# A change to a kernel

A Trainium2 kernel in raw Bass. Each change is traced through the code before it is run; then its result is given, and at the end why.

## The inputs

From the reference program:

~~~python
D_MODEL = 1024
BATCH = 1
SEQ = 256
DEPTH = 1
DEC_BATCH = 8
DEC_SEQ = 1
PAST_LEN = 1024
PAGE_SIZE = 128
HEAD_DIM = 64
NSA_HEADS = 8
NSA_GROUPS = 2
NSA_HPG = NSA_HEADS // NSA_GROUPS
CMP_BLK = 32
CMP_STRIDE = 16
SEL_BLK = 64
N_SEL = 16
WINDOW = 512
MOBA_HEADS = 8
MOBA_BLK = 256
MOBA_TOPK = 3
N_BUCKETS = 32
MAX_DISTANCE = 1024
PEER_HEADS = 8
PEER_N_KEYS = 128
PEER_HALF = 128
PEER_TOPK = 16
N_EXPERTS = PEER_N_KEYS * PEER_N_KEYS
NSA_QB = 64
MOBA_QB = 16
PEER_BLK = 256
DN_ALPHA = (2 * DEPTH) ** 0.25
DN_BETA = (8 * DEPTH) ** -0.25
LN_EPS = 1e-5
NEG = -1e30
SPLIT_SIZES = (NSA_HEADS * HEAD_DIM, 4 * NSA_GROUPS * HEAD_DIM, 2 * NSA_GROUPS * HEAD_DIM,
               3 * NSA_HEADS, MOBA_HEADS * HEAD_DIM, 2 * MOBA_HEADS * HEAD_DIM, 2 * D_MODEL)
N_IN = sum(SPLIT_SIZES)
kernel_name = 'hybrid_nsa_moba_peer_step'
_drawn_inputs = setup_inputs
def setup_inputs(seed: int = 0) -> dict:
    key = jax.random.key(seed)
    ks = jax.random.split(key, 24)
    f32 = jnp.float32
    n_pages = PAST_LEN // PAGE_SIZE
    n_pool = (DEC_BATCH * n_pages * 5) // 4
    win_len = min(WINDOW, PAST_LEN)
    def nrm(k, shape, scale):
        return jax.random.normal(k, shape, f32) * scale
    page_table = jax.random.permutation(ks[5], n_pool)[:DEC_BATCH * n_pages].reshape(DEC_BATCH, n_pages).astype(jnp.int32)
    return {
        'x_prompt': nrm(ks[0], (BATCH, SEQ, D_MODEL), 1.0),
        'x_sample': nrm(ks[1], (DEC_BATCH, DEC_SEQ, D_MODEL), 1.0),
        'cache_nsa': nrm(ks[2], (DEPTH, n_pool, PAGE_SIZE, 4, NSA_GROUPS, HEAD_DIM), 1.0),
        'cache_moba': nrm(ks[3], (DEPTH, n_pool, PAGE_SIZE, 2, MOBA_HEADS, HEAD_DIM), 1.0),
        'state_nsa_win': nrm(ks[4], (DEPTH, DEC_BATCH, win_len, 2, NSA_GROUPS, HEAD_DIM), 1.0),
        'page_table': page_table,
        'w_in': nrm(ks[6], (DEPTH, D_MODEL, N_IN), D_MODEL ** -0.5),
        'nsa_cmp_pe': nrm(ks[7], (DEPTH, 2, CMP_BLK, HEAD_DIM), 0.02),
        'nsa_cmp_w': nrm(ks[8], (DEPTH, 2, CMP_BLK, HEAD_DIM, HEAD_DIM), (CMP_BLK * HEAD_DIM) ** -0.5),
        'w_branch_a': nrm(ks[9], (DEPTH, NSA_HEADS * HEAD_DIM, D_MODEL), (NSA_HEADS * HEAD_DIM) ** -0.5),
        'w_branch_b': nrm(ks[10], (DEPTH, MOBA_HEADS * HEAD_DIM, D_MODEL), (MOBA_HEADS * HEAD_DIM) ** -0.5),
        'w_out': nrm(ks[11], (DEPTH, D_MODEL, D_MODEL), DN_BETA * D_MODEL ** -0.5),
        'ln1_g': 1.0 + nrm(ks[12], (DEPTH, D_MODEL), 0.02),
        'ln1_b': nrm(ks[13], (DEPTH, D_MODEL), 0.02),
        'peer_wq': nrm(ks[14], (DEPTH, D_MODEL, PEER_HEADS * 2 * PEER_HALF), D_MODEL ** -0.5),
        'peer_keys': nrm(ks[15], (DEPTH, PEER_HEADS, 2, PEER_N_KEYS, PEER_HALF), PEER_HALF ** -0.5),
        'peer_u': nrm(ks[16], (DEPTH, N_EXPERTS, D_MODEL), D_MODEL ** -0.5),
        'peer_v': nrm(ks[17], (DEPTH, N_EXPERTS, D_MODEL), DN_BETA),
        'ln2_g': 1.0 + nrm(ks[18], (DEPTH, D_MODEL), 0.02),
        'ln2_b': nrm(ks[19], (DEPTH, D_MODEL), 0.02),
        'rel_bias': nrm(ks[20], (N_BUCKETS, NSA_HEADS + MOBA_HEADS), 0.5),
    }
def setup_inputs(seed=0):
    import zlib
    import numpy as np
    out = dict(_drawn_inputs(seed))
    spreads = {}
    factors = {'nsa_cmp_pe': 3.829, 'ln2_g': 2.91, 'ln2_b': 2.842}
    for name, (base, spread) in spreads.items():
        noise = np.random.default_rng([zlib.crc32(name.encode()), seed]).standard_normal(out[name].shape)
        drawn = base * np.exp(spread * noise) if base else spread * noise
        out[name] = jnp.asarray(drawn.astype(out[name].dtype))
    for name, factor in factors.items():
        out[name] = (out[name] * factor).astype(out[name].dtype)
    return out
~~~

## The kernel

This version passes the check below. Parts that the changes do not touch are left out, as marked.

~~~python
import math
from contextlib import ExitStack
import concourse.bass as bass
from concourse import mybir
F32 = mybir.dt.float32
U32 = mybir.dt.uint32
I32 = mybir.dt.int32
ALU = mybir.AluOpType
ACT = mybir.ActivationFunctionType
AXX = mybir.AxisListType.X
P = 128
D = 1024
KD = D // P
TP = 256
NB = 8
T = TP + NB
HD = 64
# ... lines 18 to 20 left out
NPG = PAST // PAGE
# ... lines 22 to 25 left out
ALPHA = 2.0 ** 0.25
EPS = 1e-5
ROWS = NB * 8
TOPK = 16
NH = 8
T_QA, T_QB, T_KC, T_VC, T_KS, T_VS, T_KW, T_VW, T_KB, T_VB, T_GATE, T_MRG = 0, 4, 8, 9, 10, 11, 12, 13, 14, 18, 22, 23
NT_IN = T_MRG + 16
KV0 = T_KC
NKV = T_GATE - T_KC
W_CONV = T_MRG
W_MRG = W_CONV + 2
W_BRANCH = W_MRG + 16
W_OUT = W_BRANCH + 8
W_Q = W_OUT + 8
NW = W_Q + 16
RING = 8
PGRING = 3
PGW = 640
STRIP = 32
STRIPS = P // STRIP
UNROLL = 2
GROUPS = 8
SHIFTS = 16
HEAD_T = 2
SLOTS = 8
# ... lines 51 to 57 stand in the diff
C_HM = C_MASKC + 2
C_GSUM = C_HM + 8
C_SELB = C_GSUM + ROWS
# ... lines 61 to 68 left out
C_HMM = C_KRED + 8
C_SELM = C_HMM + 8
NCONST = C_SELM + 8
# ... lines 72 to 77 stand in the diff
        slots.append(slot)
        before.append(last.get(slot))
        last[slot] = n
# ... lines 81 to 83 left out
W_SLOT, W_BEFORE, W_LOADS = ring_slots()
# ... lines 85 to 89 left out
ROWS_S = NB * NH
class Chain:
    def __init__(self, eng, sem):
        self.eng, self.sem, self.base, self.off = eng, sem, 0, 0
# ... lines 94 to 97 left out
    def loose(self, ins):
        self.off += 1
        ins.then_inc(self.sem, 1)
    def settle(self):
        self.eng.wait_ge(self.sem, self.base + self.off)
    def enter(self, i, per, first=0):
        self.start, self.per = self.base + self.off, per
# ... lines 105 to 108 left out
def hybrid_layer(nc, a):
    ctx = ExitStack()
    with ctx:
        def sb(name, shape, dt=F32):
            return ctx.enter_context(nc.sbuf_tensor(name, shape, dt))
        def sem(name):
            return ctx.enter_context(nc.semaphore(name))
        cst = sb("cst", [P, NCONST])
        x_n = sb("x_n", [P, 3, D])
        xT_r = sb("xT_r", [P, KD * T])
        feat_r = sb("feat_r", [P, NT_IN * T])
        kv_n = sb("kv_n", [P, 2, NKV, P])
        ring = sb("ring", [P, RING, D])
        big = sb("big", [P, 16384])
        pg_r = sb("pg_r", [P, NPG * PGW])
        ps = ctx.enter_context(nc.psum_tensor("ps", [P, 8, 512], F32))
# ... lines 125 to 131 left out
        ident = cst[:, C_ID:C_ID + P]
        feat = feat_r[:, :].rearrange("p (n t) -> p n t", t=T)
        xT = xT_r[:, :].rearrange("p (k t) -> p k t", t=T)
# ... lines 135 to 140 left out
        xT2 = xT2_flat.rearrange("p (k t) -> p k t", t=T)
        o_n = big[:, 0:2048].rearrange("p (t h d) -> p t h d", t=2, h=16)
        qz = big[:, 2048:3072].rearrange("p (m r t) -> p m r t", m=2, r=2)
# ... lines 144 to 151 stand in the diff
        pw = big[0:ROWS, 2050:2563]
        pc = big[0:ROWS, 2563:2626]
        pTm = big[:, 2626:3138].rearrange("p (g r) -> p g r", r=ROWS)
        pTs = big[:, 3138:3650].rearrange("p (g r) -> p g r", r=ROWS)
        pTw = big[:, 3650:3906].rearrange("p (g r) -> p g r", r=ROWS)
# ... lines 157 to 164 stand in the diff
        x_flat = x_n[:, :, :].rearrange("p t d -> p (t d)")
# ... lines 166 to 174 stand in the diff
        dev1 = sb("dev1", [P, 2, 3])
        lnT = sb("lnT", [P, 2, KD])
        vc_dT = xT_r[:, 0:NB * NCMP_D]
# ... lines 178 to 180 left out
        qbd_m = xT_r[:, 0:NB * P].rearrange("p (b j r) -> p b j r", b=NB, j=NPAIR)
        qa_r = sb("qa_r", [P, NB * ROWS])
        qbd_a = qa_r[:, :].rearrange("p (b r) -> p b r", b=NB)
# ... lines 184 to 194 stand in the diff
        oneh = kv_flat[:, 3088:3344]
        val = kv_flat[:, 3344:3376].rearrange("p (c k) -> p c k", c=2)
        idu = kv_flat[:, 3376:3408].bitcast(U32).rearrange("p (c k) -> p c k", c=2)
# ... lines 198 to 207 left out
        alpha_id = qa_r[:, 0:P]
        ln_rows = pg_r[:, 0:4096].rearrange("p (n d) -> p n d", n=4)
# ... lines 210 to 222 left out
        s_scr = nc.dram_tensor("s_scr", (NB, NH * 256), F32).ap()
        cst_in, tab_in, oh_in, pt_in, xT_in, x_in = (sem(n) for n in ("cst_in", "tab_in", "oh_in", "pt_in", "xT_in", "x_in"))
        pe_in = sem("pe_in")
        w_in = [sem(f"w_in{i}") for i in range(RING)]
        w_used = sem("w_used")
# ... lines 228 to 243 left out
        biasd_mm, biasd_sb, qbd_sb, ez_sb, sd_mm = (
# ... lines 245 to 247 left out
        od_mm, od_sb, oc_mm, oTd_sb = (sem(n) for n in ("od_mm", "od_sb", "oc_mm", "oTd_sb"))
        m_sb, mix_sb, ln_in, h_sb, hT_mm, hT_sb = (
            sem(n) for n in ("m_sb", "mix_sb", "ln_in", "h_sb", "hT_mm", "hT_sb"))
        keys_in, q_sb, sc_mm, sc_sb = (sem(n) for n in ("keys_in", "q_sb", "sc_mm", "sc_sb"))
        fsub_sb, gexp_sb, e_sb, hs_out, gs_out, es_out, hrep_in, gks_in, eis_in = (
            sem(n) for n in ("fsub_sb", "gexp_sb", "e_sb", "hs_out", "gs_out", "es_out", "hrep_in", "gks_in", "eis_in"))
        idx_st, idx_go = sem("idx_st"), sem("idx_go")
        uv_in = [sem(f"uv_in{i}") for i in range(SLOTS)]
        dot_sb, v_used, gel_sb = sem("dot_sb"), sem("v_used"), sem("gel_sb")
        ss_out, ss_in = sem("ss_out"), sem("ss_in")
        diag_sb, nm_sb, y_sb, dve_go = sem("diag_sb"), sem("nm_sb"), sem("y_sb"), sem("dve_go")
        nrm_sb, csh_sb = sem("nrm_sb"), sem("csh_sb")
        var_sb, std_sb = sem("var_sb"), sem("std_sb")
# ... lines 261 to 266 stand in the diff
        oh_d = pg_r[0:32, 4096:4096 + PAST]
        block = ctx.enter_context(nc.Block())
        def kind_of(s):
            return ("cmp", "sel", "win", "moba")[s]
        def load_segment(eng, g, landed):
            page = eng.value_load(ptab[0:1, bass.ds(g, 1)], min_val=0, max_val=79)
            eng.dma_start(big[:, :].rearrange("p (g k) -> p g k", k=2 * PAGE)[:, bass.ds(g, 1), :],
                          a["pack_cmp"][bass.ds(page, 1), :, :].rearrange("a p k -> p a k")).then_inc(landed, 16)
        def load_values(eng, places, b):
            if b == 0:
                for half in range(2):
                    eng.wait_ge(kv_used[half], NB)
# ... lines 279 to 288 left out
        def _(sp):
# ... lines 290 to 295 left out
            def weight(n):
                if W_BEFORE[n] is not None:
                    sp.wait_ge(w_used, W_BEFORE[n] + 1)
                sp.dma_start(ring[:, W_SLOT[n], :], a["wall"][n]).then_inc(w_in[W_SLOT[n]], 16)
# ... lines 300 to 302 left out
            with sp.Fori(1, turns) as it:
                for j in range(RING):
                    sp.wait_ge(w_used, it * RING + (j + 1 - RING))
                    sp.dma_start(ring[:, j:j + 1, :], a["wall"][bass.ds(it * RING + j, 1), :, :].rearrange("a p c -> p a c")
                                 ).then_inc(w_in[j], 16)
# ... lines 308 to 314 stand in the diff
                for g in range(4):
                    page = sp.value_load(ptab[0:1, bass.ds(b * NPG + (first_page + g), 1)], min_val=0, max_val=79)
                    sp.dma_start(pages[:, buf * 4 + g:buf * 4 + g + 1, :],
# ... lines 318 to 325 stand in the diff
            sp.wait_ge(s_sb_, 4 * NPAIR - 1)
            sp.dma_start(xT2_flat, a["xT"]).then_inc(xT_in, 16)
            load_values(sp, (0, 2), 0)
            load_values(sp, (0, 2), 1)
            for n in range(W_MRG + PGRING, W_MRG + 8 + PGRING):
                weight(n)
            for b in range(2, NB):
# ... lines 333 to 363 stand in the diff
            sp.wait_ge(gs_out, 16)
            sp.wait_ge(es_out, 16)
            with nc.allow_non_contiguous_dma(reason="a small re-layout"):
                for h in range(NH):
                    sp.dma_start(gk_s[:, h:h + 1], g_scr.rearrange("n (h k) -> n k h", h=NH)[:, :, h:h + 1]).then_inc(gks_in, 16)
                    sp.dma_start(eidx_s[:, h:h + 1], e_scr.rearrange("n (h k) -> n k h", h=NH)[:, :, h:h + 1]).then_inc(eis_in, 16)
            sp.wait_ge(y_sb, 1)
            sp.dma_start(a["y_prompt"][0:P, :], x_n[:, 0, :]).then_inc(out_y, 16)
            sp.wait_ge(y_sb, 2)
            sp.dma_start(a["y_prompt"][P:TP, :], x_n[:, 1, :]).then_inc(out_y, 16)
            sp.wait_ge(y_sb, 3)
            sp.dma_start(a["y_sample"], x_n[0:NB, 2, :]).then_inc(out_y, 16)
# ... lines 376 to 379 left out
        def _(pool):
# ... lines 381 to 400 left out
            def stage_q(j, first):
                for m, tile in ((0, T_QA), (1, T_QB)):
                    done = (qza_sb, qzb_sb)[m]
# ... lines 404 to 429 left out
            def fetch_turn(turn, half, idx_ap):
                zero = isinstance(turn, int) and turn == 0
                pool.tensor_copy(idx_r[:, half, :], idx_ap).then_inc(idx_st, 1)
                pool.wait_ge(idx_st, turn + 1)
                pool.sem_inc(idx_go, 1)
                for g in range(TURN_G):
                    if not zero:
                        pool.wait_ge(v_used, turn * SLOTS + (UNROLL * (g + 1) - SLOTS))
# ... lines 438 to 443 stand in the diff
                pool.wait_ge(e_sb, found(tt, h))
                pool.sem_inc(idx_go, 1)
                for i in range(HEAD_T):
# ... lines 447 to 451 left out
            pool.wait_ge(eis_in, 16 * NH)
            fetch_turn(TURN0[2], 0, eidx_s[:, :])
        @block.scalar
        def _(act):
# ... lines 456 to 499 left out
            def exps(u, s):
                act.wait_ge(mx_sb, u + 1)
                w = NCMP_P if s == 0 else None
                for t in range(2):
                    for r in range(2):
# ... lines 505 to 507 left out
                        else:
                            lo = 2 * TP + r * P if t == 0 else r * TP
# ... lines 510 to 533 left out
            done = 0
# ... lines 535 to 544 left out
            for i in range(2):
                act.wait_ge(proj_sb, T_MRG + 2 + 8)
                nc.scalar.activation(feat[:, T_MRG + 4 * i:T_MRG + 4 * i + 4, :], feat[:, T_MRG + 4 * i:T_MRG + 4 * i + 4, :], ACT.Sigmoid
# ... lines 548 to 582 stand in the diff
                nc.scalar.activation(bexp[0:r, c, :], best[0:r, c, :], ACT.Exp, bias=nbest[0:r, c:c + 1],
                                     accum_out=gsum[0:r, c:c + 1]).then_inc(gexp_sb, 1)
            def weights(g, q, weight_of, sample=False):
                act.wait_ge(dot_sb, g * UNROLL + UNROLL)
                nc.scalar.activation(gel[:, q, :], dots[:, q, :], ACT.Gelu).then_inc(gel_sb, 1)
                if not (isinstance(g, int) and g < GROUPS):
                    act.wait_ge(v_used, g * UNROLL + (UNROLL - GROUPS * UNROLL))
# ... lines 590 to 592 left out
                own.settle()
                for s in range(UNROLL):
                    out, src = (diag[:, q, s, 0:NB], cst[:, C_KRED:C_KRED + NB]) if sample else (diag[:, q, s, :], ident)
# ... lines 596 to 602 stand in the diff
                if q == 0:
                    act.wait_ge(nm_sb, found(tt, h))
                weights(h * GROUPS + (TURN_G * TURN0[tt] + q), q,
                        lambda s: gk[:, tt, bass.ds(h * TOPK + (q * UNROLL + s), 1)])
            def heads(tt, lo, hi):
                with act.Fori(lo, hi) as h:
                    own.enter(h, GROUPS * UNROLL, lo)
# ... lines 610 to 615 stand in the diff
            keep_scores(1)
            for n in range(2, AHEAD):
# ... lines 618 to 632 stand in the diff
            for q in range(GROUPS):
                head_group(1, 0, q)
# ... lines 635 to 638 left out
            act.wait_ge(gks_in, 16 * NH)
# ... lines 640 to 644 left out
        def _(pe):
            mm, tp = nc.tensor.matmul, nc.tensor.transpose
# ... lines 647 to 847 left out
            for b in range(NB):
# ... lines 849 to 872 left out
                mm(ps[strip[0], moba, :], pnz[:, b, 0:8], new, start=False, stop=True).then_inc(od_mm, 1)
                if b:
# ... lines 875 to 914 stand in the diff
                    for i in range(4):
# ... lines 916 to 939 stand in the diff
                        mm(ps[:, 4 + 2 * tt + c, :], alpha_id, x_n[:, tt, c * 512:(c + 1) * 512], start=True, stop=False)
                    else:
                        mm(ps[0:NB, c, :], alpha_id[0:NB, 0:NB], x_n[0:NB, 2, c * 512:(c + 1) * 512], start=True, stop=False)
            def add_rows(tt, h, q):
                for s in range(UNROLL):
                    slot = (q % TURN_G) * UNROLL + s
                    pe.wait_ge(diag_sb, h * TOPK + (SLOTS * TURN0[tt] + q * UNROLL + s + 1))
# ... lines 947 to 957 left out
            key_scores(1)
            for n in range(2, AHEAD):
# ... lines 960 to 976 stand in the diff
                    for q in range(GROUPS):
                        add_rows(tt, h, q)
# ... lines 979 to 983 left out
        def _(dve):
            own = Chain(dve, dve_own)
            v = nc.vector
            TT, TS, STT = v.tensor_tensor, v.tensor_scalar, v.scalar_tensor_tensor
# ... lines 988 to 1016 left out
            for c in range(2):
                dve.wait_ge(csh_sb, 4 * (c + 1))
                half = [slice(g * HD, (g + 1) * HD) for g in range(2)]
# ... lines 1020 to 1189 left out
            TT(pnz[:, :, :], sm[0:NB, 96:120].unsqueeze(1).broadcast_to([NB, NB, 24]),
               cst[0:NB, C_DIAG:C_DIAG + 8].unsqueeze(2).broadcast_to([NB, NB, 24]), ALU.mult).then_inc(pnz_sb, 1)
            def own_columns(b):
                dve.wait_ge(od_mm, b + 1)
# ... lines 1194 to 1196 left out
                TT(sel_m[:, b % 2, :], ps[:, 4 + 2 * (b % 2), :], cst[:, C_MM:C_MM + 512], ALU.mult).then_inc(od_sb, 1)
            dve.wait_ge(proj_sb, T_MRG + 2 + 8)
            v.memset(ps[:, 4:8, :], 0.0).then_inc(strips_zero, 1)
            for b in range(NB):
                own_columns(b)
            dve.wait_ge(oc_mm, NB)
# ... lines 1203 to 1261 stand in the diff
                src = xr if src is None else src
                own.loose(v.bn_stats(stats[0:r, 0:6], src[:, 0:512]))
                own.loose(v.bn_stats(stats[0:r, 6:12], src[:, 512:1024]))
                own.settle()
                own(v.bn_aggr(stats[0:r, 12:14], stats[0:r, 0:12].rearrange("p (a b) -> p a b", a=2)))
                TS(stats[0:r, 14:15], stats[0:r, 13:14], EPS, None, ALU.add).then_inc(var_sb, 1)
                dve.wait_ge(std_sb, norms[0] + 1)
# ... lines 1269 to 1273 left out
            def find(tt, h, part):
# ... lines 1275 to 1277 left out
                carry = lambda: dve.sem_inc(dve_go, 1)
                def largest(k):
# ... lines 1280 to 1282 left out
                    own.settle()
                    carry()
                    for i in halves:
# ... lines 1286 to 1292 stand in the diff
                        own.loose(v.match_replace(rest[0:r, i, :], val[0:r, i, 0:8], rest[0:r, i, :], -3.0e38))
                    own.settle()
                elif part == 1:
# ... lines 1296 to 1327 left out
            def normalise(tt, h, count):
# ... lines 1329 to 1332 left out
                dve.sem_inc(nm_sb, 1)
            def dot(g, q, turn, hrow):
                if not (isinstance(g, int) and g < GROUPS):
                    dve.wait_ge(gel_sb, g + (1 - GROUPS))
                for s in range(UNROLL):
                    slot = (q % TURN_G) * UNROLL + s
# ... lines 1339 to 1348 stand in the diff
                    for job in after.get(q, ()):
# ... lines 1350 to 1372 stand in the diff
                        6: [(1, 1, 0)], 7: [(1, 1, 1)]}, {6: [(1, 0, NH + 1)], 7: [(2, 0, FOUND_S)]})
            at = own.base + own.off
            steady(1, 0)
            per = own.base + own.off - at
# ... lines 1377 to 1440 left out
    cols = lambda lo, n: w[:, lo:lo + n]
# ... lines 1442 to 1451 left out
    branch = np.concatenate([wa, i["w_branch_b"][0]], axis=0)
    wall = np.concatenate([tiles(w_feat)[:T_MRG], conv.reshape(2, P, D), tiles(w_feat)[T_MRG:], tiles(branch), tiles(i["w_out"][0]), tiles(i["peer_wq"][0])], axis=0)
# ... lines 1454 to 1472 left out
    keysT = i["peer_keys"][0].reshape(16, P, P).transpose(2, 0, 1)
# ... lines 1474 to 1500 left out
~~~

## The check

Each version is built for the chip and then run in the instruction-level simulator with its race detector on. The run must end, and the outputs must be finite and agree with the reference within bounds. A version can fail by a data race, a semaphore race, a deadlock, NaN or inf, wrong values, a read of memory that it has not written, or a refusal by the build. The simulator fills memory that was never written with NaN and refuses most reads of bytes that still belong to an earlier tile. The race detector takes semaphore waits and drains, with what follows from them, as order. Queue order serves between TensorE's matmuls and transposes, except in the row-tile case below; on another engine it does not order a compute instruction's write after an earlier compute instruction's read, whatever the distance. It also counts as data races, when nothing orders them, two engines on one PSUM bank and 32-partition quadrant, reads included; two matmuls from different row tiles of one tiling mode into one bank and quadrant; and two Pool instructions in which different Q7 cores both read or both write the same 16 partitions, the cores being counted from each operand's start partition. A wait on an engine's compute instruction covers its earlier compute instructions. Most reads of SBUF or PSUM bytes last written under another tensor's name are refused, padding included.

## Change 1, to the kernel above

~~~diff
--- before.py
+++ after.py
@@ -51,7 +51,7 @@
 TURN_G = SLOTS // UNROLL
 TURN0 = (0, P // 8, P // 4)
 TURNS = P // 4 + 1
-AHEAD = 16 + 2 - 3 * 4
+AHEAD = 4
 C_ID = 0
 C_ONE = C_ID + P
 C_MASKC = C_ONE + P
@@ -72,6 +72,11 @@
 def ring_slots():
     slots, before, loads, last, count = [], [], [], {}, {}
     for n in range(NW):
+        if W_OUT <= n < W_Q:
+            slots.append(None)
+            before.append(None)
+            loads.append(None)
+            continue
         slot = n % RING if n < W_MRG else (n - W_MRG) % PGRING if n < W_BRANCH else (n - W_BRANCH + PGRING) % RING
         if n >= W_BRANCH and n - W_BRANCH < RING and slot >= PGRING:
             last[slot] = None
@@ -144,8 +149,9 @@
         s_p = big[:, 3072:4608].rearrange("p (r c) -> p r c", r=2)
         pT = big[:, 4608:5376]
         biasd = big[:, 5376:7426].rearrange("p (m k) -> p m k", m=2)
-        win_k = big[:, 7426:11522].rearrange("p (b k) -> p b k", b=NB)
-        win_v = big[:, 11522:15618].rearrange("p (b c d) -> p b c d", b=NB, c=4)
+        win_v = big[:, 8192:12288].rearrange("p (b c d) -> p b c d", b=NB, c=4)
+        win_k = big[:, 12288:16384].rearrange("p (b k) -> p b k", b=NB)
+        w_out = [big[:, at:at + 4 * D].rearrange("p (n k) -> p n k", n=4) for at in (12288, 8192)]
         pm = big[:, 0:1025]
         psl = big[0:ROWS, 1025:2050]
         half0 = pg_r[:, 4096:5120].rearrange("p (n k) -> p n k", k=512)
@@ -157,8 +163,7 @@
         pTc = big[0:NCMP_D, 3906:3970]
         sel_m = big[:, 3970:4994].rearrange("p (r c) -> p r c", r=2)
         sel_n = big[:, 4994:5250].rearrange("p (r c) -> p r c", r=2)
-        mT = big[:, 0:KD * T].rearrange("p (k t) -> p k t", t=T)
-        mixT = big[:, 2640:2640 + 2 * T].rearrange("p (r t) -> p r t", r=2)
+        mT = feat_r[:, 8 * T:16 * T].rearrange("p (k t) -> p k t", t=T)
         oT = feat_r[:, 0:KD * T].rearrange("p (k t) -> p k t", t=T)
         kc_dk = sb("kc_dk", [P, NB * NCMP_D])
         bc_keep = sb("bc_keep", [P, 240])
@@ -166,9 +171,8 @@
         brev = x_flat[0:16, 0:384]
         smp_n = x_flat[0:NB, 0:NKV * P].rearrange("p (n c) -> p n c", c=P)
         vc_dn = x_flat[0:NCMP_D, NKV * P:NKV * P + NB * P].rearrange("p (b c) -> p b c", b=NB)
-        o_part = big[:, 15618:15874]
-        imp, seg, blk = big[0:ROWS, 15874:15937], big[0:ROWS, 15937:15993], big[0:ROWS, 15993:16041]
-        mtmp = big[:, 2112:2112 + T]
+        o_part = big[:, 7426:7682]
+        imp, seg, blk = big[0:ROWS, 7682:7745], big[0:ROWS, 7745:7801], big[0:ROWS, 7801:7849]
         stats = sb("stats", [P, 16])
         stats1 = sb("stats1", [P, 3, 12])
         mean_var = sb("mean_var", [P, 3, 2])
@@ -184,11 +188,14 @@
         ez = sb("ez", [P, 2 * ROWS + P])
         gz = sb("gz", [24, ROWS])
         pnz = sb("pnz", [NB, NB, 24])
-        scores = feat_r[:, 0:6144]
-        keysT = feat_r[:, 6144:8192].rearrange("p (n k) -> p n k", n=16)
+        scores = feat_r[:, 0:4096]
+        scores_s = feat_r[:, 6144:8192]
+        keysT = (feat_r[:, 16 * T:16 * T + D].rearrange("p (n k) -> p n k", n=8), pg_r[:, 4096:5120].rearrange("p (n k) -> p n k", n=8))
         h_rep = feat_r[:, 8192:9216]
         kv_flat = kv_n[:, :, :, :].rearrange("p t n c -> p (t n c)")
         diag = kv_flat[:, 0:2048].rearrange("p (g s k) -> p g s k", g=GROUPS, s=UNROLL)
+        mtmp = kv_flat[:, 1256:1256 + T]
+        mixT = kv_flat[:, 1520:1520 + 2 * T].rearrange("p (r t) -> p r t", r=2)
         qT2 = kv_flat[:, 2048:2048 + 2 * T].rearrange("p (r t) -> p r t", r=2)
         rest = kv_flat[:, 2576:2832].rearrange("p (c k) -> p c k", c=2)
         cand = kv_flat[:, 2832:3088]
@@ -261,6 +268,8 @@
         mgate_sb, mixt_mm, mixt_sb, kev_sb = (sem(n) for n in ("mgate_sb", "mixt_mm", "mixt_sb", "kev_sb"))
         MRG_BANK = [(3, 4)[i % 2] if i < 8 else i % 2 for i in range(16)]
         EXP_AFTER = (1, 2, 2, 2)
+        brt_mm, m0_sb, out0_mm, q0_mm = (sem(n) for n in ("brt_mm", "m0_sb", "out0_mm", "q0_mm"))
+        wo_in, lnT_in = [sem("wo_in0"), sem("wo_in1")], sem("lnT_in")
         out_w, out_kv, out_y = sem("out_w"), sem("out_kv"), sem("out_y")
         dve_own, pool_own, act_own = sem("dve_own"), sem("pool_own"), sem("act_own")
         oh_rev = feat_r[0:33, 0:384]
@@ -308,7 +317,7 @@
             for n in range(turns * RING, W_MRG + PGRING):
                 weight(n)
             sp.wait_ge(pt_in, 16)
-            sp.wait_ge(w_used, W_MRG)
+            sp.wait_ge(w_used, W_CONV)
             def load_chunk(which, b, first_page, buf, uses):
                 if uses is not None:
                     sp.wait_ge(kv_used[buf], uses)
@@ -318,8 +327,10 @@
                                  a["pack_kv"][which, bass.ds(page, 1), :, :].rearrange("a p c -> p a c")).then_inc(kv_in[buf], 16)
             for half in range(2):
                 if half == 0:
-                    for b in range(2):
-                        load_chunk(0, b, 0, b, None)
+                    load_chunk(0, 0, 0, 0, None)
+                    sp.dma_start(a["win_sample"][:, 0:511, :], a["win_state"][:, 1:512, :]).then_inc(out_w, 16)
+                    sp.wait_ge(w_used, W_MRG)
+                    load_chunk(0, 1, 0, 1, None)
                 with sp.Fori(1 - half, NB // 2) as i:
                     for r in range(2):
                         load_chunk(0, i * 2 + r, 4 * half, r, i + NB // 2 * half)
@@ -333,31 +344,35 @@
                 load_values(sp, (0, 2), b)
                 if W_MRG + 8 + PGRING + b - 2 < W_BRANCH:
                     weight(W_MRG + 8 + PGRING + b - 2)
-            sp.wait_ge(od_mm, NB)
+            def load_out(c):
+                sp.dma_start(w_out[c], a["wall"][W_OUT + 4 * c:W_OUT + 4 * c + 4].rearrange("n p k -> p n k")).then_inc(wo_in[c], 16)
+            sp.wait_ge(od_mm, NB - 1)
             for n in range(W_BRANCH, W_OUT):
                 weight(n)
+            sp.wait_ge(sd_mm, 1)
+            load_out(0)
+            sp.wait_ge(od_mm, NB)
+            load_out(1)
             sp.wait_ge(out_kv, 16 * 9)
             sp.dma_start(x_n[:, 0:2, :], a["x_prompt"].rearrange("(t p) d -> p t d", p=P)).then_inc(x_in, 16)
             sp.dma_start(x_n[0:NB, 2, :], a["x_sample"]).then_inc(x_in, 16)
+            sp.dma_start(lnT[:, :, :], a["ln1_T"]).then_inc(lnT_in, 16)
+            for c in range(2):
+                sp.dma_start(keysT[c], a["keysT"][:, 8 * c:8 * c + 8, :]).then_inc(keys_in, 16)
+            for n in range(W_Q, W_Q + 2):
+                weight(n)
             for i, nm in enumerate(("ln1_g", "ln1_b", "ln2_g", "ln2_b")):
-                sp.wait_ge(w_used, W_BRANCH)
                 sp.dma_start(ln_rows[:, i, :], a[nm].broadcast_to([P, D])).then_inc(ln_in, 16)
-            sp.dma_start(lnT[:, :, :], a["ln1_T"]).then_inc(ln_in, 16)
-            for n in range(W_OUT, W_Q):
-                weight(n)
-            sp.dma_start(a["win_sample"][:, 0:511, :], a["win_state"][:, 1:512, :]).then_inc(out_w, 16)
-            sp.wait_ge(m_sb, 8)
-            sp.dma_start(keysT, a["keysT"]).then_inc(keys_in, 16)
-            for n in range(W_Q, NW):
+            for n in range(W_Q + 2, NW):
                 weight(n)
             sp.wait_ge(h_sb, 3)
             sp.dma_start(h_scr, x_n[0:NB, 2, :]).then_inc(hs_out, 16)
             sp.wait_ge(hs_out, 16)
             sp.dma_start(h_rep, h_scr.unsqueeze(1).broadcast_to([NB, TOPK, D])).then_inc(hrep_in, 16)
-            sp.wait_ge(sc_sb, 32)
-            sp.dma_start(s_scr, scores[0:NB, 4096:6144]).then_inc(ss_out, 16)
+            sp.wait_ge(sc_sb, 34)
+            sp.dma_start(s_scr, scores_s[0:NB, :]).then_inc(ss_out, 16)
             sp.wait_ge(ss_out, 16)
-            sp.dma_start(scores[0:ROWS_S, 4096:4352], s_scr.rearrange("b (h k) -> (b h) k", h=NH)).then_inc(ss_in, 16)
+            sp.dma_start(scores_s[0:ROWS_S, 0:256], s_scr.rearrange("b (h k) -> (b h) k", h=NH)).then_inc(ss_in, 16)
             sp.wait_ge(nm_sb, FOUND_S)
             sp.dma_start(g_scr.rearrange("b (h k) -> (b h) k", h=NH), gk[0:ROWS_S, 2, 0:TOPK]).then_inc(gs_out, 16)
             sp.dma_start(e_scr.rearrange("b (h k) -> (b h) k", h=NH), eidx[0:ROWS_S, 2, 0:TOPK]).then_inc(es_out, 16)
@@ -438,6 +453,8 @@
                         pool.sem_inc(idx_go, 1)
                     for s in range(UNROLL):
                         slot = g * UNROLL + s
+                        if zero and slot == SLOTS // 2:
+                            pool.wait_ge(w_used, W_Q)
                         off = bass.IndirectOffsetOnAxis(ap=idx_r[:, half, slot:slot + 1], axis=0)
                         pool.indirect_dma_start(uv_rows[:, slot, :], None, a["peer_uv"], off).then_inc(uv_in[slot], 16)
             def rows_of_head(tt, h):
@@ -548,35 +565,45 @@
                                      ).then_inc(mgate_sb, 1)
             for i in range(8, 16):
                 merge_copy(i)
-            for n in range(8):
-                act.wait_ge(w_used, W_OUT + n + 1)
-                if n >= 2:
-                    act.wait_ge(mixt_mm, n - 1)
-                nc.scalar.copy(mixT[:, n % 2, :], ps[:, n % 2, 0:T]).then_inc(mixt_sb, 1)
             def deviation(n):
                 tt = n
                 r = P if tt < 2 else NB
-                act.wait_ge(var_sb, n + 2)
+                act.wait_ge(var_sb, n + 3)
                 nc.scalar.sqrt(stats[0:r, 15:16], stats[0:r, 14:15]).then_inc(std_sb, 1)
-            act.wait_ge(var_sb, 1)
-            nc.scalar.sqrt(dev1[:, 0, :], dev1[:, 1, :]).then_inc(std_sb, 1)
-            act.wait_ge(ln_in, 80)
-            for tt in (0, 2):
+            def features(tt):
                 act.wait_ge(hT_mm, tt + 1)
                 r = P if tt < 2 else NB
                 for k in range(KD):
                     nc.scalar.activation(xT[:, k, tt * P:tt * P + r], ps[:, (2, 4, 6)[tt] + k // 4, (k % 4) * P:(k % 4) * P + r], ACT.Identity,
                                          bias=lnT[:, 1, k:k + 1], scale=lnT[:, 0, k:k + 1]).then_inc(hT_sb, 1)
+            act.wait_ge(var_sb, 1)
+            nc.scalar.sqrt(dev1[:, 0, 0:1], dev1[:, 1, 0:1]).then_inc(std_sb, 1)
+            act.wait_ge(lnT_in, 16)
+            features(0)
+            for n in range(2):
+                act.wait_ge(q0_mm, n + 1)
+                nc.scalar.copy(qT2[:, n, 0:P], ps[:, n, 0:P]).then_inc(q_sb, 1)
+            for n in range(2):
+                act.wait_ge(sc_mm, n + 1)
+                nc.scalar.copy(rest[:, n, :], ps[:, 2 + n, 0:P]).then_inc(sc_sb, 1)
+            for n in range(8):
+                act.wait_ge(w_used, W_OUT + n + 1)
+                if n >= 2:
+                    act.wait_ge(mixt_mm, n - 1)
+                nc.scalar.copy(mixT[:, n % 2, P:T], ps[:, n % 2, P:T]).then_inc(mixt_sb, 1)
             def query(n):
                 act.wait_ge(w_used, W_Q + n + 1)
-                if n >= 2:
-                    act.wait_ge(sc_mm, n - 1)
-                nc.scalar.copy(qT2[:, n % 2, :], ps[:, n % 2, 0:T]).then_inc(q_sb, 1)
+                if n < 2:
+                    nc.scalar.copy(qT2[:, n, P:T], ps[:, n, P:T]).then_inc(q_sb, 1)
+                else:
+                    act.wait_ge(sc_mm, n + 1)
+                    nc.scalar.copy(qT2[:, n % 2, :], ps[:, n % 2, 0:T]).then_inc(q_sb, 1)
             def keep_scores(n):
-                act.wait_ge(sc_mm, n + 1)
-                nc.scalar.copy(scores.rearrange("p (t n k) -> p t n k", t=3, n=16)[:, 0:2, n, :],
-                               ps[:, 2 + n % 2, 0:2 * P].rearrange("p (t k) -> p t k", t=2)).then_inc(sc_sb, 1)
-                nc.scalar.copy(scores[0:NB, (32 + n) * P:(33 + n) * P], ps[0:NB, 2 + n % 2, 2 * P:3 * P]).then_inc(sc_sb, 1)
+                act.wait_ge(sc_mm, n + 3)
+                first = 1 if n < 2 else 0
+                nc.scalar.copy(scores.rearrange("p (t n k) -> p t n k", t=2, n=16)[:, first:2, n, :],
+                               ps[:, 2 + n % 2, first * P:2 * P].rearrange("p (t k) -> p t k", k=P)).then_inc(sc_sb, 1)
+                nc.scalar.copy(scores_s[0:NB, n * P:(n + 1) * P], ps[0:NB, 2 + n % 2, 2 * P:3 * P]).then_inc(sc_sb, 1)
             def expert_exps(count, c):
                 r = (P, ROWS_S)[c]
                 act.wait_ge(fsub_sb, count)
@@ -596,7 +623,7 @@
                     nc.scalar.activation(out, src, ACT.Copy, scale=wts[:, q, s:s + 1]).then_inc(diag_sb, 1)
             def head_group(tt, h, q):
                 last = isinstance(h, int) and h == NH - 1
-                if q == 4 and not (last and tt == 1):
+                if q == (6 if tt == 0 and isinstance(h, int) and h == 0 else 4) and not (last and tt == 1):
                     expert_exps(NH + 1 if last else h + (NH + 3) if tt else found(0, h + 1), 0)
                 if q == 6 and last and tt == 0:
                     expert_exps(FOUND_S, 1)
@@ -610,6 +637,11 @@
                     for q in range(GROUPS):
                         head_group(tt, h, q)
                 own.leave(hi - lo)
+            expert_exps(1, 0)
+            act.wait_ge(var_sb, 2)
+            nc.scalar.sqrt(dev1[:, 0, 1:3], dev1[:, 1, 1:3]).then_inc(std_sb, 1)
+            features(1)
+            features(2)
             query(0)
             query(1)
             keep_scores(0)
@@ -618,15 +650,17 @@
                 query(n)
                 if n > 2:
                     keep_scores(n - 1)
-            expert_exps(1, 0)
+            act.wait_ge(mixt_mm, 8)
             head_group(0, 0, 0)
             head_group(0, 0, 1)
-            for g in range(17 - AHEAD):
+            for g in range(11):
                 for i in range(2):
                     head_group(0, *divmod(2 * g + 2 + i, GROUPS))
-                if AHEAD + g < 16:
-                    query(AHEAD + g)
+                query(AHEAD + g)
                 keep_scores(AHEAD + g - 1)
+            query(15)
+            keep_scores(14)
+            keep_scores(15)
             heads(0, 3, 7)
             for q in range(GROUPS):
                 head_group(0, 7, q)
@@ -875,40 +909,29 @@
                     columns(b - 1)
                 merge_gate(8 + b)
             columns(NB - 1)
-            pe.wait_ge(oTd_sb, 1)
+            pe.wait_ge(od_sb, NB)
             pe.wait_ge(proj_sb, T_MRG + 2 + 16)
+            def branch(n, cols, done):
+                w = W_BRANCH + n
+                for m in range(2):
+                    for k in range(4):
+                        last = mm(ps[:, 4 + 2 * (n % 2) + m, cols], ring[:, W_SLOT[w], (m * 4 + k) * P:(m * 4 + k + 1) * P], oT[:, m * 4 + k, cols],
+                                  start=(k == 0), stop=(k == 3))
+                last.then_inc(done, 1)
+            first, others = slice(0, P), slice(P, T)
             for n in range(8):
                 w = W_BRANCH + n
                 pe.wait_ge(w_in[W_SLOT[w]], 16 * W_LOADS[w])
                 if n >= 2:
-                    pe.wait_ge(m_sb, n - 1)
-                for m in range(2):
-                    for k in range(4):
-                        last = mm(ps[:, 4 + 2 * (n % 2) + m, 0:T], ring[:, W_SLOT[w], (m * 4 + k) * P:(m * 4 + k + 1) * P], oT[:, m * 4 + k, :],
-                                  start=(k == 0), stop=(k == 3))
-                last.then_inc(w_used, 1)
-            pe.wait_ge(m_sb, 8)
-            def mix_rows(n):
-                pe.wait_ge(mixt_sb, n + 1)
-                if n >= 2:
-                    pe.wait_ge(mix_sb, n - 1)
-                for tt in range(3):
-                    r = P if tt < 2 else NB
-                    last = tp(ps[0:r, 2 + n % 2, tt * P:(tt + 1) * P], mixT[:, n % 2, tt * P:tt * P + r], ident)
-                last.then_inc(mixt_mm, 1)
-            for n in range(8):
-                w = W_OUT + n
-                pe.wait_ge(w_in[W_SLOT[w]], 16 * W_LOADS[w])
-                if n >= 2:
-                    pe.wait_ge(mixt_sb, n - 1)
+                    pe.wait_ge(m0_sb, n - 1)
+                branch(n, first, brt_mm)
+            pe.wait_ge(m0_sb, 8)
+            for c in range(2):
+                pe.wait_ge(wo_in[c], 16)
                 for k in range(KD):
-                    last = mm(ps[:, n % 2, 0:T], ring[:, W_SLOT[w], k * P:(k + 1) * P], mT[:, k, :], start=(k == 0), stop=(k == KD - 1))
-                last.then_inc(w_used, 1)
-                if n:
-                    mix_rows(n - 1)
-            mix_rows(7)
-            pe.wait_ge(mix_sb, 8)
-            for tt in range(3):
+                    last = mm(ps[:, c, :], mT[:, k, first], w_out[c][:, :, k * P:(k + 1) * P], start=(k == 0), stop=(k == KD - 1))
+                last.then_inc(out0_mm, 1)
+            def rows_to_features(tt):
                 r = P if tt < 2 else NB
                 pe.wait_ge(nrm_sb, tt + 1)
                 for half in range(2):
@@ -916,24 +939,69 @@
                         k = half * 4 + i
                         last = tp(ps[:, 2 + 2 * tt + half if tt < 2 else 6 + half, i * P:i * P + r], x_n[0:r, tt, k * P:(k + 1) * P], ident[0:r, 0:r])
                 last.then_inc(hT_mm, 1)
+            def features_times(n, cols, done):
+                w = W_Q + n
+                for k in range(KD):
+                    last = mm(ps[:, n % 2, cols], ring[:, W_SLOT[w], k * P:(k + 1) * P], xT[:, k, cols], start=(k == 0), stop=(k == KD - 1))
+                last.then_inc(done, 1)
+            def keys_of(n):
+                return keysT[n // 8][:, n % 8, :]
+            pe.wait_ge(oTd_sb, 1)
+            for n in range(8):
+                if n >= 2:
+                    pe.wait_ge(m_sb, n - 1)
+                branch(n, others, w_used)
+                if n == 2:
+                    rows_to_features(0)
+                if n == 5:
+                    pe.wait_ge(hT_sb, KD)
+                    for i in range(2):
+                        w = W_Q + i
+                        pe.wait_ge(w_in[W_SLOT[w]], 16 * W_LOADS[w])
+                        features_times(i, first, q0_mm)
+                if n == 6:
+                    pe.wait_ge(keys_in, 32)
+                    for i in range(2):
+                        pe.wait_ge(q_sb, i + 1)
+                        mm(ps[:, 2 + i, first], qT2[:, i, first], keys_of(i), start=True, stop=True).then_inc(sc_mm, 1)
+            pe.wait_ge(m_sb, 8)
+            def mix_rows(n):
+                pe.wait_ge(mixt_sb, n + 1)
+                if n < 2:
+                    pe.wait_ge(sc_sb, n + 1)
+                else:
+                    pe.wait_ge(mix_sb, n - 1)
+                for tt in (1, 2):
+                    r = P if tt < 2 else NB
+                    last = tp(ps[0:r, 2 + n % 2, tt * P:(tt + 1) * P], mixT[:, n % 2, tt * P:tt * P + r], ident)
+                last.then_inc(mixt_mm, 1)
+            for n in range(8):
+                if n >= 2:
+                    pe.wait_ge(mixt_sb, n - 1)
+                for k in range(KD):
+                    last = mm(ps[:, n % 2, others], w_out[n // 4][:, n % 4, k * P:(k + 1) * P], mT[:, k, others], start=(k == 0), stop=(k == KD - 1))
+                last.then_inc(w_used, 1)
+                if n:
+                    mix_rows(n - 1)
+            mix_rows(7)
+            pe.wait_ge(mix_sb, 8)
+            rows_to_features(1)
+            rows_to_features(2)
             pe.wait_ge(hT_sb, 3 * KD)
-            pe.wait_ge(keys_in, 16)
             def key_scores(n):
-                pe.wait_ge(q_sb, n + 1)
+                pe.wait_ge(q_sb, n + 3)
                 if n >= 2:
-                    pe.wait_ge(sc_sb, 2 * (n - 1))
-                for tt in range(3):
+                    pe.wait_ge(sc_sb, 2 * n)
+                for tt in range(1 if n < 2 else 0, 3):
                     r = P if tt < 2 else NB
-                    last = mm(ps[0:r, 2 + n % 2, tt * P:(tt + 1) * P], qT2[:, n % 2, tt * P:tt * P + r], keysT[:, n, :], start=True, stop=True)
+                    last = mm(ps[0:r, 2 + n % 2, tt * P:(tt + 1) * P], qT2[:, n % 2, tt * P:tt * P + r], keys_of(n), start=True, stop=True)
                 last.then_inc(sc_mm, 1)
             def query(n):
                 w = W_Q + n
                 pe.wait_ge(w_in[W_SLOT[w]], 16 * W_LOADS[w])
                 if n >= 2:
-                    pe.wait_ge(q_sb, n - 1)
-                for k in range(KD):
-                    last = mm(ps[:, n % 2, 0:T], ring[:, W_SLOT[w], k * P:(k + 1) * P], xT[:, k, :], start=(k == 0), stop=(k == KD - 1))
-                last.then_inc(w_used, 1)
+                    pe.wait_ge(q_sb, n + 1)
+                features_times(n, others if n < 2 else slice(0, T), w_used)
             def residual(tt):
                 for c in range(2):
                     if tt < 2:
@@ -960,17 +1028,17 @@
                 query(n)
                 if n > 2:
                     key_scores(n - 1)
-            pe.wait_ge(h_sb, 4)
+            pe.wait_ge(h_sb, 1)
             residual(0)
-            residual(1)
             for g in range(12):
                 for i in range(2):
                     add_rows(0, *divmod(2 * g + i, GROUPS))
-                if AHEAD + g < 16:
-                    query(AHEAD + g)
-                if AHEAD + g <= 16:
-                    key_scores(AHEAD + g - 1)
-            pe.wait_ge(q_sb, 16)
+                query(AHEAD + g)
+                key_scores(AHEAD + g - 1)
+            key_scores(15)
+            pe.wait_ge(h_sb, 3)
+            residual(1)
+            pe.wait_ge(q_sb, 18)
             residual(2)
             for tt, first in ((0, 3), (1, 0)):
                 with pe.Fori(first, 7) as h:
@@ -1203,59 +1271,66 @@
             v.tensor_copy(oT[:, :, TP:T], ps[:, 3, 0:64].rearrange("p (b k) -> p k b", k=8)).then_inc(oTd_sb, 1)
             dve.wait_ge(mgate_sb, 2)
             dve.wait_ge(proj_sb, T_MRG + 2 + 16)
+            first, others = slice(0, P), slice(P, T)
+            def gate_sum(n, cols, done):
+                bank = 4 + 2 * (n % 2)
+                own.loose(TT(mT[:, n, cols], ps[:, bank, cols], feat[:, T_MRG + n, cols], ALU.mult))
+                own.loose(TT(mtmp[:, cols], ps[:, bank + 1, cols], feat[:, T_MRG + 8 + n, cols], ALU.mult))
+                own.settle()
+                own(TT(mT[:, n, cols], mT[:, n, cols], mtmp[:, cols], ALU.add))
+                dve.sem_inc(done, 1)
             for n in range(8):
-                dve.wait_ge(w_used, W_BRANCH + n + 1)
-                bank = 4 + 2 * (n % 2)
-                own.loose(TT(mT[:, n, :], ps[:, bank, 0:T], feat[:, T_MRG + n, :], ALU.mult))
-                own.loose(TT(mtmp[:, 0:T], ps[:, bank + 1, 0:T], feat[:, T_MRG + 8 + n, :], ALU.mult))
+                dve.wait_ge(brt_mm, n + 1)
+                gate_sum(n, first, m0_sb)
+            def gate_sum_others(lo, hi):
+                for n in range(lo, hi):
+                    dve.wait_ge(w_used, W_BRANCH + n + 1)
+                    gate_sum(n, others, m_sb)
+            own(v.memset(mean_var[:, :, :], 1.0))
+            dve.wait_ge(x_in, 32)
+            for c in range(2):
+                half = slice(c * 512, (c + 1) * 512)
+                dve.wait_ge(out0_mm, c + 1)
+                own(STT(x_n[:, 0, half], x_n[:, 0, half], ALPHA, ps[:, c, :], ALU.mult, ALU.add))
+                own.loose(v.bn_stats(stats1[:, 0, 6 * c:6 * c + 6], x_n[:, 0, half]))
+            own.settle()
+            own(v.bn_aggr(mean_var[:, 0, :], stats1[:, 0, :].rearrange("p (a b) -> p a b", a=2)))
+            TS(dev1[:, 1, 0:1], mean_var[:, 0, 1:2], EPS, None, ALU.add).then_inc(var_sb, 1)
+            gate_sum_others(0, 1)
+            dve.wait_ge(std_sb, 1)
+            own(v.reciprocal(dev1[:, 1, 0:1], dev1[:, 0, 0:1]))
+            TS(x_n[:, 0, :], x_n[:, 0, :], mean_var[:, 0, 0:1], dev1[:, 1, 0:1], ALU.subtract, ALU.mult).then_inc(nrm_sb, 1)
+            gate_sum_others(1, 8)
+            def mix_others(lo, hi):
+                for n in range(lo, hi):
+                    dve.wait_ge(mixt_mm, n + 1)
+                    cols = slice(n * P, (n + 1) * P)
+                    own.loose(STT(x_n[:, 1, cols], x_n[:, 1, cols], ALPHA, ps[:, 2 + n % 2, P:2 * P], ALU.mult, ALU.add))
+                    own.loose(STT(x_n[0:NB, 2, cols], x_n[0:NB, 2, cols], ALPHA, ps[0:NB, 2 + n % 2, 2 * P:3 * P], ALU.mult, ALU.add))
+                    own.settle()
+                    dve.sem_inc(mix_sb, 1)
+            def norm_others():
+                for tt in (1, 2):
+                    r = P if tt < 2 else NB
+                    for half in range(2):
+                        own.loose(v.bn_stats(stats1[0:r, tt, 6 * half:6 * half + 6], x_n[0:r, tt, half * 512:(half + 1) * 512]))
                 own.settle()
-                TT(mT[:, n, :], mT[:, n, :], mtmp[:, 0:T], ALU.add).then_inc(m_sb, 1)
-                dve.wait_ge(m_sb, n + 1)
-            own(v.memset(mean_var[:, :, :], 1.0))
-            def half_stats(half):
-                for tt in range(3):
+                for tt in (1, 2):
                     r = P if tt < 2 else NB
-                    own.loose(v.bn_stats(stats1[0:r, tt, 6 * half:6 * half + 6], x_n[0:r, tt, half * 512:(half + 1) * 512]))
-            dve.wait_ge(x_in, 32)
-            for n in range(8):
-                dve.wait_ge(mixt_mm, n + 1)
-                cols = slice(n * P, (n + 1) * P)
-                own(STT(x_n[:, 0:2, cols], x_n[:, 0:2, cols], ALPHA, ps[:, 2 + n % 2, 0:2 * P].rearrange("p (t c) -> p t c", t=2), ALU.mult, ALU.add))
-                STT(x_n[0:NB, 2, cols], x_n[0:NB, 2, cols], ALPHA, ps[0:NB, 2 + n % 2, 2 * P:3 * P], ALU.mult, ALU.add).then_inc(mix_sb, 1)
-                if n % 4 == 3:
-                    dve.wait_ge(mix_sb, n + 1)
-                    half_stats(n // 4)
-            own.settle()
-            for tt in range(3):
+                    own.loose(v.bn_aggr(mean_var[0:r, tt, :], stats1[0:r, tt, :].rearrange("p (a b) -> p a b", a=2)))
+                own.settle()
+                TS(dev1[:, 1, 1:3], mean_var[:, 1:3, 1], EPS, None, ALU.add).then_inc(var_sb, 1)
+                dve.wait_ge(std_sb, 2)
+                own(v.reciprocal(dev1[:, 1, 1:3], dev1[:, 0, 1:3]))
+                for tt in (1, 2):
+                    r = P if tt < 2 else NB
+                    TS(x_n[0:r, tt, :], x_n[0:r, tt, :], mean_var[0:r, tt, 0:1], dev1[0:r, 1, tt:tt + 1], ALU.subtract, ALU.mult).then_inc(nrm_sb, 1)
+            def layer_rows(tt):
                 r = P if tt < 2 else NB
-                own.loose(v.bn_aggr(mean_var[0:r, tt, :], stats1[0:r, tt, :].rearrange("p (a b) -> p a b", a=2)))
-            own.settle()
-            TS(dev1[:, 1, :], mean_var[:, :, 1], EPS, None, ALU.add).then_inc(var_sb, 1)
-            dve.wait_ge(std_sb, 1)
-            own(v.reciprocal(dev1[:, 1, :], dev1[:, 0, :]))
-            for tt in range(3):
-                r = P if tt < 2 else NB
-                TS(x_n[0:r, tt, :], x_n[0:r, tt, :], mean_var[0:r, tt, 0:1], dev1[0:r, 1, tt:tt + 1], ALU.subtract, ALU.mult).then_inc(nrm_sb, 1)
-            dve.wait_ge(ln_in, 80)
-            dve.wait_ge(hT_mm, 2)
-            for k in range(KD):
-                TS(xT[:, k, P:TP], ps[:, 4 + k // 4, (k % 4) * P:(k % 4 + 1) * P], lnT[:, 0, k:k + 1], lnT[:, 1, k:k + 1], ALU.mult, ALU.add).then_inc(hT_sb, 1)
-            dve.wait_ge(nrm_sb, 3)
-            dve.wait_ge(hT_mm, 3)
-            for i, op in ((0, ALU.mult), (1, ALU.add)):
-                for tt in range(3):
-                    r = P if tt < 2 else NB
-                    x = TT(x_n[0:r, tt, :], x_n[0:r, tt, :], ln_rows[0:r, i, :], op)
-                    if i == 0:
-                        own.loose(x)
-                    else:
-                        x.then_inc(h_sb, 1)
-                if i == 0:
-                    own.settle()
-            own(TS(alpha_id, ident, ALPHA, None, ALU.mult))
-            v.engine_nop().then_inc(h_sb, 1)
-            dve.wait_ge(h_sb, 4)
-            norms = [1]
+                own(TT(x_n[0:r, tt, :], x_n[0:r, tt, :], ln_rows[0:r, 0, :], ALU.mult))
+                own(TT(x_n[0:r, tt, :], x_n[0:r, tt, :], ln_rows[0:r, 1, :], ALU.add))
+                dve.sem_inc(h_sb, 1)
+            norms = [2]
             def layer_norm(tt, g, done, src=None):
                 r = P if tt < 2 else NB
                 xr = x_n[0:r, tt, :]
@@ -1286,7 +1361,10 @@
                         own.loose(v.max_index(idu[0:r, i, k:k + 8], val[0:r, i, k:k + 8], rest[0:r, i, :]))
                     own.settle()
                 if part == 0:
-                    own(v.tensor_copy(rest[0:r, :, :].rearrange("p c k -> p (c k)"), scores[0:r, bass.ds(h * 256 + tt * 2048, 256)]))
+                    if tt == 2:
+                        own(v.tensor_copy(rest[0:r, :, :].rearrange("p c k -> p (c k)"), scores_s[0:r, 0:256]))
+                    elif tt or not isinstance(h, int) or h:
+                        own(v.tensor_copy(rest[0:r, :, :].rearrange("p c k -> p (c k)"), scores[0:r, bass.ds(h * 256 + tt * 2048, 256)]))
                     largest(0)
                     carry()
                     for i in halves:
@@ -1339,10 +1417,10 @@
                     dve.wait_ge(uv_in[slot], turn * 16 + 16)
                     v.tensor_tensor_reduce(out=uv_rows[:, slot, 0:D], in0=uv_rows[:, slot, 0:D], in1=hrow, scale=1.0, scalar=0.0,
                                            op0=ALU.mult, op1=ALU.add, accum_out=dots[:, q, s:s + 1]).then_inc(dot_sb, 1)
-            def head(tt, h, before, after, scored=None):
+            def head(tt, h, before, after, scored={}):
                 for q in range(GROUPS):
-                    if q == 6 and scored is not None:
-                        dve.wait_ge(sc_sb, scored)
+                    if q in scored:
+                        dve.wait_ge(sc_sb, scored[q])
                     for job in before.get(q, ()):
                         find(*job)
                     dot(h * GROUPS + (TURN_G * TURN0[tt] + q), q, h * HEAD_T + (TURN0[tt] + q // TURN_G), x_n[:, tt, :])
@@ -1350,23 +1428,31 @@
                         normalise(*job)
             def steady(tt, h):
                 head(tt, h, {0: [(tt, h + 1, 2)], 1: [(tt, h + 1, 3)], 6: [(tt, h + 2, 0)], 7: [(tt, h + 2, 1)]},
-                     {6: [(tt, h + 1, h + (NH + 3) if tt else h + 2)]}, None if tt else h * 4 + 12)
+                     {6: [(tt, h + 1, h + (NH + 3) if tt else h + 2)]}, {} if tt else {6: h * 4 + 14})
             def heads(tt, lo, hi, per):
                 with dve.Fori(lo, hi) as h:
                     own.enter(h, per, lo)
                     steady(tt, h)
                 own.leave(hi - lo)
-            dve.wait_ge(sc_sb, 4)
+            dve.wait_ge(sc_sb, 2)
             for part in range(4):
                 find(0, 0, part)
+                mix_others(2 * part, 2 * part + 2)
+            norm_others()
+            own(TS(alpha_id, ident, ALPHA, None, ALU.mult))
+            dve.wait_ge(ln_in, 64)
+            dve.wait_ge(hT_mm, 1)
+            layer_rows(0)
             normalise(0, 0, 1)
-            dve.wait_ge(sc_sb, 8)
-            find(0, 1, 0)
-            find(0, 1, 1)
+            head(0, 0, {3: [(0, 1, 0)], 4: [(0, 1, 1)], 5: [(0, 1, 2)], 6: [(0, 1, 3), (0, 2, 0)], 7: [(0, 2, 1)]},
+                 {6: [(0, 1, 2)]}, {3: 10, 6: 14})
+            dve.wait_ge(hT_mm, 3)
+            layer_rows(1)
+            layer_rows(2)
             at = own.base + own.off
-            steady(0, 0)
+            steady(0, 1)
             per = own.base + own.off - at
-            heads(0, 1, 6, per)
+            heads(0, 2, 6, per)
             head(0, 6, {0: [(0, 7, 2)], 1: [(0, 7, 3)], 6: [(1, 0, 0)], 7: [(1, 0, 1)]}, {6: [(0, 7, NH)]})
             dve.wait_ge(ss_in, 16)
             head(0, 7, {0: [(1, 0, 2)], 1: [(1, 0, 3)], 2: [(2, 0, 0)], 3: [(2, 0, 1)], 4: [(2, 0, 2)], 5: [(2, 0, 3)],
~~~

### Trace

1. The diff, in order.
 - `AHEAD` goes from 6 to 4.
 - `ring_slots` skips W_OUT..W_Q.
 - `win_v`, `win_k` and `w_out` take big columns 8192..16383; `mT` goes to feat_r 2112..4223; `o_part`, `imp`, `seg`, `blk` go to big 7426..7848.
 - `scores`, `scores_s`, `keysT` re-lay feat_r and pg_r; `mtmp` and `mixT` go to kv_flat 1256..2047.
 - New semaphores: brt_mm, m0_sb, out0_mm, q0_mm, wo_in, lnT_in.
 - SP: earlier page chunk, earlier branch weights, `load_out`, reordered loads, sc_sb 34.
 - Pool: a w_used wait in turn 0.
 - ACT: tile 0's features, queries and scores come first.
 - PE: branch split into first and others, out0 in banks 0 and 1, tile 0 path, query counts.
 - DVE: split gate sums and norms, `head(0, 0, ...)` with `scored` as a dictionary.

2. Ring. W_Q has slot (16+3)%8 = 3, whose last user is W_BRANCH, so its load waits w_used W_BRANCH+1. That increment sits on `branch(n, others, w_used)`, later on PE than the first-column read of the same slot. W_Q+8 takes slot 3 again and waits W_Q+1, given by `query(0)` after `features_times(0, first, q0_mm)`. The slots hold.

3. Do the new big ranges collide? `biasd` ends at 7426, the small tiles end at 7849, win_v is 8192..12287 and win_k 12288..16383. `load_out(1)` over win_v waits od_mm NB. `load_out(0)` over win_k waits sd_mm 1, whose producer is left out. The ranges themselves are disjoint.

4. feat_r. `mT` is 2112..4223 and keysT[0] 4224..5247; gates start at 23*264 = 6072. `scores` (0..4095) covers oT and most of mT, but `keep_scores` waits sc_mm n+3, after PE's last mT read. `scores_s` covers gates that DVE has read before m_sb 8. Disjoint in time.

5. kv_flat. `mtmp` is written in `gate_sum(0, first, m0_sb)` before DVE's `dve.wait_ge(x_in, 32)`, and only SP is seen waiting for `out_kv`. Can a KV output DMA still be reading those columns? The issuing lines, and any earlier wait on another engine, are left out. This stays open as a possible race.

6. PSUM banks in the tile 0 path. PE's branch uses 4..7 after od_sb NB. out0 uses 0 and 1 after proj_sb. `rows_to_features(0)` uses 2 and 3 after `oTd_sb`, which covers DVE's read of bank 3. q0 rewrites 0 and 1 after hT_sb 8, which follows nrm_sb and so DVE's reads. sc rewrites 2 and 3 after the same wait. `mix_rows(n)` for n<2 waits sc_sb n+1. Each reuse has a wait for the last reader; the PSUM page of the Trainium skill requires such separation by bank and quadrant.

7. Mix phase for a cycle. ACT's copy 7 waits mixt_mm 6, which is mix_rows(5), which waits mix_sb 4, given by DVE after find part 1. So ACT reaches `expert_exps(1, 0)` without needing DVE's part 2 first. `mix_others(6, 8)` needs mix_rows(7), which needs mix_sb 6. No cycle. dev1 counts: var_sb 1, 2, then n+3; `norms = [2]` agrees.

8. Query counts. q_sb starts at 2; copy n makes it n+3. PE key_scores n waits n+3; query n≥2 waits n+1, which is copy n-2. sc_mm: 2 first, then n+3 after key_scores n; ACT query n waits n+1. sc_sb: 2 first, then each `keep_scores(n)` adds 2, giving 4+2n after n. SP's 34 is n=15. All consistent.

9. DVE's thresholds. `{3: 10, 6: 14}` in head 0: find(0,1,0) needs scores 2 and 3, 4+2*3 = 10. find(0,2,0) needs 4 and 5, giving 14. The steady form `h * 4 + 14` needs n = 2h+5, also equal. As data conditions these are right. The remaining question is whether ACT can supply them in time, since ACT also consumes DVE's dots.

10. ACT before head 0: `query(0)`, `query(1)`, `keep_scores(0)`, `keep_scores(1)`, then n=2: query; n=3: query and `keep_scores(2)`. AHEAD is 4, so the loop ends there. sc_sb = 2 + 3*2 = 8.

11. ACT then runs `head_group(0, 0, 0)` and `head_group(0, 0, 1)`, then the first loop turn, g=0:
 - i=0: divmod(2, 8) is head 0, q=2; i=1: q=3.
 - only afterwards `query(AHEAD + g)` = query(4) and `keep_scores(AHEAD + g - 1)` = keep_scores(3).
 `weights(g, q, ...)` begins `act.wait_ge(dot_sb, g * UNROLL + UNROLL)`. For q=3 the group index is 3, so ACT waits dot_sb 8.

12. DVE in `head(0, 0, ...)`: q=0, 1, 2 do a dot each, two increments of dot_sb per dot, so dot_sb = 6. At q=3 the first statement is `if q in scored: dve.wait_ge(sc_sb, scored[q])`, that is sc_sb 10, ahead of the find job and ahead of `dot(3, ...)`. ACT has given 8. The two missing increments are those of `keep_scores(3)`, behind `head_group(0, 0, 3)` on ACT.

13. Can anything else break this? dot_sb is incremented, in the printed lines, only by DVE's `tensor_tensor_reduce`. sc_sb is incremented only by ACT: the two `rest` copies and `keep_scores`. PE can run ahead no further: key_scores(3) sits after its own add_rows for groups 0 and 1, so its result may be ready, but the copy is ACT's. ACT executes its own waits in program order, so keep_scores(3) cannot pass the stuck wait. A second tie of the same shape stands at q=6: sc_sb 14 needs keep_scores(5), behind ACT's groups 6 and 7.

14. Did the old form have the same tie? Before, AHEAD was 6: ACT did keep_scores up to 4 before head 0, find(0,1) waited sc_sb 8 outside the dots, and q=6 needed 12, given by keep_scores(5) after groups 2 and 3. The supply led the demand there. With 4 ahead it trails by one copy.

15. Weighing. The cycle is fixed by program order and holds on every schedule: DVE waits sc_sb 10 before dot group 3, while ACT waits dot_sb 8 before making sc_sb 10. The mtmp write of step 5 is only a possible race resting on unseen lines. The forecast is that the run stops in head 0 of tile 0, with ACT and DVE waiting on each other.

Verdict before the run: it deadlocks (chance of passing: 4 in 100).

### Result

The version failed with a data race.

~~~text
RaceCondition: Single-core race (core 0)
WRITE(kv_n) without proper synchronization with prior op READ(kv_n) that updates out_kv to 48, but this WRITE only waited on out_kv >= 0. The prior op is SDMA packets on HWDGE queue of Activation (qActDynamicHW) engines 0,1,2,3,4,5,6,7,8,9,10,11,12,13,14,15 (#24 on engine 0).
Prior Instruction I-2500 : ACT DMACopy out=[dt.float32@moba_prompt_set:[[1024, 128], [1, 1024]]] in=[dt.float32@kv_n_set+768:[[3584, 128], [1, 1024]]] queue=qActDynamicHW mode=Copy oob_is_err=True cce_op=AluOpType.bypass single_packet=False ant_dge_precooked=True  update:S[out_kv]+=16
Current Instruction I-6578 : DVE TensorTensor out=[dt.float32@kv_n_set+1256:[[3584, 128], [1, 128]]] in=[dt.float32@ps_set+2560:[[4096, 128], [1, 128]], dt.float32@feat_r_set+8184:[[10296, 128], [1, 128]]] op=AluOpType.mult  update:S[dve_own]++1
~~~

## Trying a fix

Step 5: DVE I-6578 writes `mtmp`, column 1256, without waiting for ACT's DMA I-2500, `out_kv` 48. A 144 wait before the first `gate_sum` covers all nine outputs. Steps 11 to 13 hold another fault: `keep_scores` trails; moving copies before each group pair leads both thresholds.

~~~diff
--- before.py
+++ after.py
@@ -655,8 +655,8 @@
             head_group(0, 0, 1)
             for g in range(11):
+                query(AHEAD + g)
+                keep_scores(AHEAD + g - 1)
                 for i in range(2):
                     head_group(0, *divmod(2 * g + 2 + i, GROUPS))
-                query(AHEAD + g)
-                keep_scores(AHEAD + g - 1)
             query(15)
             keep_scores(14)
@@ -1280,4 +1280,5 @@
                 own(TT(mT[:, n, cols], mT[:, n, cols], mtmp[:, cols], ALU.add))
                 dve.sem_inc(done, 1)
+            dve.wait_ge(out_kv, 16 * 9)
             for n in range(8):
                 dve.wait_ge(brt_mm, n + 1)
~~~

The full `out_kv` count orders every counted output before `mtmp`. ACT then gives `sc_sb` 10 after groups 0 and 1, and 14 after groups 4 and 5, before DVE's dots 3 and 6 are needed. PE already has its queries and key scores between the same pairs, so the counts close. The new wait could stall if a left-out output were issued late. Another hidden race is the larger risk, but passing is more likely. Chance of passing: 72 in 100.

The patched version passed the check.

The patched version passed, so the run bears out both edits together; the patched version was not run on a chip, and neither hunk was tested alone. The `out_kv` wait cures the race, and the reordering keeps AHEAD at 4. What it gives up is any overlap of the first-column gate sums with outputs still counted in `out_kv`. That the count is nine outputs of 16 rests on SP's printed wait, as most issuing lines are left out.

## Why change 1 failed

The deciding rule comes from the message and the stated check: between a DMA's read and a VectorE write, only waits and drains, with what follows from them, give order. Before the change `mtmp` stood in `big`, away from the output's source. The chip is exposed too: the Trainium skill's architecture page calls unsynchronised access to the same memory a real hazard, and a late DMA would send gate products to the output. Whether timing would overlap is not run.

The trace in hindsight. Step 5 reached the place: "`mtmp` is written in `gate_sum(0, first, m0_sb)` before DVE's `dve.wait_ge(x_in, 32)`". It then left the race open, without working out which printed wait could reach DVE. Following `brt_mm` back to the weights, which SP issues ahead of `sp.wait_ge(out_kv, 16 * 9)`, shows that this printed chain carries no order.

Step 15 then ranked it as only possible, below the deadlock. The gate sums run before `find(0, 0, part)`, so an unordered write there is met long before head 0.

Steps 9 to 13 recount correctly: at the wait for 10, `sc_sb` stands at 8, while ACT wants `dot_sb` 8 with 6 given. No run showed that deadlock, because the race ended the only failing one. The patched version removes both ties: each `keep_scores(AHEAD + g - 1)` now precedes the two `head_group` calls of its turn, so 10 is supplied before group 2 and 14 before group 6.

To carry over. When a scratch tile moves into a buffer that an output DMA reads, follow each new writer's waits back to that DMA's completion semaphore, and place the write against them in program order. Rank faults by where execution meets them, too.
